# A change to a kernel

A Trainium2 kernel in Tile. Each change is traced through the code before it is run; then its result is given, and at the end why.

## The inputs

From the reference program:

~~~python
D_MODEL = 1024
BATCH = 1
SEQ = 1024
DEPTH = 1
DEC_BATCH = 8
DEC_SEQ = 1
PAST_LEN = 4096
PAGE_SIZE = 128
N_HEADS_A = 8
HEAD_DIM_A = 64
D_ATTN = N_HEADS_A * HEAD_DIM_A
DILATED_PATTERNS = ((128, 1), (512, 4), (2048, 16))
MAX_WINDOW = 2048
NUM_BUCKETS = 32
MAX_DISTANCE = 2048
N_HEADS_B = 16
HEAD_DIM_B = 64
D_INNER = N_HEADS_B * HEAD_DIM_B
N_SSM_GROUPS = 2
HEADS_PER_GROUP = N_HEADS_B // N_SSM_GROUPS
D_STATE = 128
CONV_WIDTH = 4
SSD_CHUNK = 128
D_XBC = D_INNER + 2 * N_SSM_GROUPS * D_STATE
D_MIX = D_ATTN + D_INNER
D_IN_PROJ = 3 * D_ATTN + D_INNER + D_XBC + N_HEADS_B
N_MEM = 256
N_HEADS_X = 4
HEAD_DIM_X = D_MODEL // N_HEADS_X
D_FF = ((8 * D_MODEL // 3 + 127) // 128) * 128
EPS = 1e-6
NEG_INF = -1e30
kernel_name = "hymba_dilated_ssd_macaron_step"
~~~

The reference program's inputs, by name, type and shape:

~~~text
x_prompt: float32 [1, 1024, 1024]
x_sample: float32 [8, 1, 1024]
cache_win_k: float32 [1, 8, 2048, 8, 64]
cache_win_v: float32 [1, 8, 2048, 8, 64]
cache_conv: float32 [1, 8, 3, 1536]
state_ssm: float32 [1, 8, 16, 64, 128]
cache_mem_k: float32 [1, 8, 256, 4, 256]
cache_mem_v: float32 [1, 8, 256, 4, 256]
mem_prompt: float32 [1, 256, 1024]
rel_bias: float32 [32, 8]
g_ffn1: float32 [1, 1024]
w1_gate: float32 [1, 1024, 2816]
w1_up: float32 [1, 1024, 2816]
w1_down: float32 [1, 2816, 1024]
g_mix: float32 [1, 1024]
w_in: float32 [1, 1024, 4112]
conv_w: float32 [1, 4, 1536]
conv_b: float32 [1, 1536]
dt_bias: float32 [1, 16]
a_log: float32 [1, 16]
d_skip: float32 [1, 16]
g_ssm: float32 [1, 1024]
w_out: float32 [1, 1536, 1024]
g_mem: float32 [1, 1024]
w_ck: float32 [1, 1024, 1024]
w_cv: float32 [1, 1024, 1024]
g_cross: float32 [1, 1024]
w_cq: float32 [1, 1024, 1024]
w_co: float32 [1, 1024, 1024]
g_ffn2: float32 [1, 1024]
w2_gate: float32 [1, 1024, 2816]
w2_up: float32 [1, 1024, 2816]
w2_down: float32 [1, 2816, 1024]
g_final: float32 [1024]
~~~

## The kernel

This version passes the check below. Parts that the changes do not touch are left out, as marked.

~~~python
import math
from contextlib import ExitStack, nullcontext
import numpy as np
import concourse.bass as bass
import concourse.tile as tile
from concourse import mybir
from concourse._compat import with_exitstack
F32 = mybir.dt.float32
F32R = mybir.dt.float32r
I32 = mybir.dt.int32
AF = mybir.ActivationFunctionType
OP = mybir.AluOpType
PSUM = bass.MemoryType.PSUM
DRAM = bass.MemoryType.DRAM
SEQ = 1024
NDEC = 8
T = SEQ + NDEC
DM = 1024
DFF = 2816
KD = DM // 128
EPS = 1e-6
NEG = -1e30
TGS = ((0, 344), (344, 344), (688, 344))
NTT = SEQ // 128
# ... lines 25 to 33 left out
def _shape_constants():
# ... lines 35 to 45 left out
    bd64 = ((r64 % 8)[:, None] == (np.arange(512) // 64)[None]).astype(np.float32)
    g64 = ((r64 // 8)[:, None] == np.arange(8)[None]).astype(np.float32)
    return {"hot": hot, "lnc": lncb, "bd64": bd64, "g64": g64}
@with_exitstack
def tile_step(ctx, tc, a, o, dbg=None):
# ... lines 51 to 54 left out
    dp = pool(name="scratch", bufs=1, space=DRAM)
    tp = pool(name="temps", bufs=2)
    rp = pool(name="rows", bufs=1)
    wp = pool(name="weights", bufs=3)
# ... lines 59 to 61 left out
    def A(name, dt=F32R):
        return ap.tile([128, T], dt, name=name, tag="A", bufs=16)
    def X(k, name="x", dt=F32):
        tag, bufs = (("x1", 4), ("x1", 4), ("x2", 2), ("x3", 2))[k // 2]
        return xp.tile([128, T], dt, name=name, tag=tag, bufs=bufs)
    def H(tag, name, dt=F32):
        return hp_.tile([128, 1040], dt, name=name, tag=tag, bufs=3)
    def tmp(name, tag=None, shape=(128, 344), dt=F32, bufs=None):
        return tp.tile(list(shape), dt, name=name, tag=tag or name, bufs=bufs)
    def sq_():
        return tmp("sq", bufs=4)
    def acc_():
        return tmp("acc", bufs=3)
    def tap(name, tiles, rows=128):
        if name in dbg:
            for i, t in enumerate(tiles):
                nc.sync.dma_start(dbg[name][i * rows:(i + 1) * rows], t)
    ip = cp.tile([128, 128], I32, name="ip")
    nc.gpsimd.iota(ip, pattern=[[1, 128]], base=0, channel_multiplier=-1)
    ident = cp.tile([128, 128], F32, name="ident")
    nc.vector.tensor_scalar(ident, ip, 0.0, None, op0=OP.is_equal)
# ... lines 83 to 86 left out
    one_g = cp.tile([128, 1], F32, name="one_g")
    nc.vector.memset(one_g, 1.0 / 512)
    st = {"weng": nc.vector}
    def boost():
        return tc.high_priority(offset=st["off"]) if st.get("off") else nullcontext()
    def phase(es, side="left", **pools):
        for key, bufs in pools.items():
            st["n"] = st.get("n", 0) + 1
            st[key] = es.enter_context(tc.tile_pool(name=f"{key}{st['n']}", bufs=bufs, side=side,
                                                    reuse_waits="tile"))
    pp = pool(name="psum", bufs=1, space=PSUM)
    def PD(name="pd"):
        return pp.tile([128, 512], F32, name=name, tag="d", bufs=3)
    def PT(name="pt"):
        return pp.tile([128, 4, 128], F32, name=name, tag="t", bufs=2)
    def PO(name="po"):
        return pp.tile([128, 512], F32, name=name, tag="o", bufs=1)
    flat = lambda p: p.rearrange("p a b -> p (a b)")
# ... lines 105 to 121 left out
    def gain(name, k):
        c = cols[name] + k
        return gv[:, c:c + 1]
    def rstd(out, ms):
        pn, n = out.shape
        v, y, w = (tmp(nm, shape=(128, 4), bufs=4)[:pn, :n] for nm in ("rs_v", "rs_y", "rs_w"))
        nc.vector.tensor_scalar(v, ms, EPS, None, op0=OP.add)
        nc.vector.tensor_scalar(w.bitcast(I32), v.bitcast(I32), 1, None, op0=OP.logical_shift_right)
        nc.vector.tensor_scalar(y.bitcast(I32), w.bitcast(I32), -1.0, float(0x5f3759df), op0=OP.mult, op1=OP.add)
        for i in range(3):
            nc.vector.scalar_tensor_tensor(w, y, -0.5, y, op0=OP.mult, op1=OP.mult)
            nc.vector.tensor_mul(w, w, v)
            nc.vector.scalar_tensor_tensor(out if i == 2 else y, w, 1.5, y, op0=OP.add, op1=OP.mult)
    QS = (0, 115, 229)
    def rstd_row(acc, one):
        p = PT("prow")
        pf = flat(p)
        for j, q in enumerate(QS):
            nc.tensor.matmul(pf[:115, 400 + j:401 + j], acc[:, q:q + 115], one, start=True, stop=True)
        c = tmp("rs_c", shape=(128, 4), bufs=4)
        rstd(c[:115, :3], pf[:115, 400:403])
        for j, q in enumerate(QS):
            nc.tensor.transpose(pf[:, q:q + 115], c[:115, j:j + 1].to_broadcast([115, 128]), ident[:115, :115])
        return pf[:, :344]
    def norm(g):
        return {"g": g, "xh": [A(f"xh{k}") for k in range(KD)], "xl": [A(f"xl{k}") for k in range(KD)],
                "acc": [acc_() for _ in TGS], "r": rp.tile([128, T], F32, name="r", tag="r")}
    def nstat(N, x, k, ti):
        t0, n = TGS[ti]
        s = slice(t0, t0 + n)
        acc = N["acc"][ti]
# ... lines 153 to 158 left out
    def nsplit(N, x, k, ti):
        t0, n = TGS[ti]
# ... lines 161 to 164 left out
    def wload(src, tags=("wh", "wl"), eng=None):
        with boost():
            own = tags[0] == "wh"
            raw = wp.tile([128, 1040], F32, name="wr", tag="wr", bufs=2)
            w = src.shape[1] * (src.shape[2] if len(src.shape) == 3 else 1)
            dst = raw[:, :w]
            if len(src.shape) == 3:
                dst = dst.rearrange("p (k c) -> p k c", c=src.shape[2])
            nc.sync.dma_start(dst, src)
            q = wp if own else st["dp"]
            hi = q.tile([128, 1024], F32R, name=tags[0], tag=tags[0], bufs=2 if own else 3)
            lo = q.tile([128, 1024], F32R, name=tags[1], tag=tags[1], bufs=2 if own else 3)
            nc.scalar.copy(hi[:, :w], raw[:, :w])
            e = eng or st["weng"]
            e.tensor_sub(lo[:, :w], raw[:, :w], hi[:, :w].bitcast(F32))
        return hi, lo
    def blk(W, k, n=128):
        return W[0][:, k * n:(k + 1) * n], W[1][:, k * n:(k + 1) * n]
    def dense(ps, prods):
        last, i = len(prods) * 3 - 1, 0
        for (wh, wl), (h, l) in prods:
            for w, v in ((wh, h), (wh, l), (wl, h)):
                nc.tensor.matmul(ps, w, v, start=i == 0, stop=i == last)
# ... lines 188 to 194 stand in the diff
            HH = {}
            for m in range(m0, m0 + c):
                G = first[0] if m == 0 else wload(cols_of(wg, m * 128))
                U = first[1] if m == 0 else wload(cols_of(wu, m * 128))
                hh, hl = H("ha", "hh", F32R)[:, :T], H("hb", "hl", F32R)[:, :T]
                HH[m] = (hh, hl)
                for t0, n in TGS:
                    s = slice(t0, t0 + n)
                    V = [(xh[k][:, s], xl[k][:, s]) for k in range(KD)]
                    pg = PD("pg")
                    dense(pg[:, :n], [(blk(G, k), V[k]) for k in range(KD)])
                    g1 = tmp("g1")
                    nc.vector.tensor_mul(g1, pg[:, :n], r[:, s])
                    nc.scalar.activation(g1, g1, AF.Silu)
                    pu = PD("pu")
                    dense(pu[:, :n], [(blk(U, k), V[k]) for k in range(KD)])
                    u1 = tmp("u1")
                    nc.vector.tensor_mul(u1, pu[:, :n], r[:, s])
# ... lines 213 to 218 stand in the diff
                s = slice(t0, t0 + n)
                for b in range(KD):
                    pd = PD("pd")
                    dense(pd[:, :n], [(blk(D[m], b), (HH[m][0][:, s], HH[m][1][:, s])) for m in range(m0, m0 + c)])
                    nc.vector.scalar_tensor_tensor(x[b][:, s], pd[:, :n], 0.5, x[b][:, s], op0=OP.mult, op1=OP.add)
                    if end:
                        fin(b, ti)
            m0 += c
# ... lines 227 to 232 stand in the diff
    r_scr = dp.tile([8, RP], F32, name="r_scr")
    u_scr = dp.tile([8, 128, RP], F32, name="u_scr")
    bd_scr = dp.tile([64, 385], F32, name="bd_scr")
    qd_scr = dp.tile([3, 8, 512], F32, name="qd_scr")
    sd_scr = dp.tile([8, 8], F32, name="sd_scr")
    dd_scr = dp.tile([32, 8], F32, name="dd_scr")
    bc_scr = dp.tile([2, 8, 256], F32, name="bc_scr")
    cq_scr = dp.tile([4, 8, 256], F32, name="cq_scr")
    mk_scr = dp.tile([DM, 256], F32, name="mk_scr")
    mv_scr = dp.tile([256, DM], F32, name="mv_scr")
    ph = ExitStack()
    phase(ph, dp=3)
    x = [X(k, f"x{k}") for k in range(KD)]
    N = norm("g_ffn1")
# ... lines 247 to 249 left out
    first = None
    for t3 in range(3):
        tiles = []
# ... lines 253 to 257 left out
        if t3 == 0:
            first = [wload(cols_of(a[w][0], 0)) for w in ("w1_gate", "w1_up")]
# ... lines 260 to 273 left out
        for t, n, xin in tiles:
            jk = st["dp"].tile([128, DM], F32, name="xjk", tag="dl")
# ... lines 276 to 281 left out
    hv = cp.tile([128, 2, 5, 6], F32, name="hv")
    gcv = gv[:, c0:c0 + 60].rearrange("p (i m) -> p i m", m=12)
    for g in range(2):
        for d, m, n in ((0, 4 * g, 4), (4, 8 + g, 1), (5, 10 + g, 1)):
            nc.vector.tensor_scalar(hv[:, g, :, d:d + n], gcv[:, :, m:m + n], 0.5, None, op0=OP.mult)
    rel = cp.tile([32, 8], F32, name="rel")
    nc.scalar.dma_start(rel, a["rel_bias"])
    for c in range(0, RP, 288):
        cs = slice(c, c + 288)
        hot, lnc, rb = acc_()[:32, :288], acc_()[:8, :288], sq_()[:8, :288]
        nc.scalar.dma_start(hot, a["hot"][:, cs])
        nc.scalar.dma_start(lnc, a["lnc"][:, cs])
# ... lines 294 to 296 left out
        nc.sync.dma_start(r_scr[:, cs], rb)
    for h in range(8):
        nc.sync.dma_start(u_scr[h], r_scr[h:h + 1].broadcast_to([128, RP]))
    rel8 = cp.tile([32, 8, 8], F32, name="rel8")
    nc.vector.tensor_copy(rel8, rel[:, None, :].to_broadcast([32, 8, 8]))
    for c, n in ((0, 192), (192, 193)):
        hot, rb = acc_()[:32, :n], sq_()[:64, :n]
        nc.scalar.dma_start(hot, a["hot"][:, RP + c:RP + c + n])
        p = PO("prb")
# ... lines 306 to 318 stand in the diff
    mx = ExitStack()
    phase(mx, mp=1)
    mp = st["mp"]
    st["weng"] = nc.gpsimd
    pre = ExitStack()
    def proj(N, W, evac, name="pj"):
        for t0, n in TGS:
            s = slice(t0, t0 + n)
            p = PD(name)
            dense(p[:, :n], [(blk(W, k), (N["xh"][k][:, s], N["xl"][k][:, s])) for k in range(KD)])
            with boost():
                evac(p[:, :n], s, n)
    r = M["r"]
    def qkv(hp):
        tag = "hb" if hp % 2 else "ha"
        q32, k32, v32 = (H(tag, nm)[:, :T] for nm in ("q32", "k32", "v32"))
        for i, (dst, sc) in enumerate(((q32, 0.125), (k32, 1.0), (v32, 1.0))):
            W = wload(cols_of(w_in, i * 512 + hp * 128))
            def ev(p, s, n, dst=dst, sc=sc):
                nc.vector.scalar_tensor_tensor(dst[:, s], p, sc, r[:, s], op0=OP.mult, op1=OP.mult)
            proj(M, W, ev, "pqkv")
        pd8 = PT("pd8")
        for i, v in enumerate((q32, k32, v32)):
            nc.tensor.transpose(pd8[:8, i], v[:, SEQ:T], ident)
        for i, n in ((0, 2), (2, 1)):
            c8 = acc_()[:8, :n * 128]
            nc.vector.tensor_copy(c8, flat(pd8)[:8, i * 128:(i + n) * 128])
# ... lines 346 to 361 stand in the diff
    wdt = pq.tile([128, KD, 16], F32, name="wdt")
    nc.sync.dma_start(wdt, cols_of(w_in, 4096, 16))
    wdr = pq.tile([128, KD, 32], F32R, name="wdr")
    nc.scalar.copy(wdr[:, :, 0:16], wdt)
    nc.vector.tensor_sub(wdr[:, :, 16:32], wdt, wdr[:, :, 0:16].bitcast(F32))
    dtb = pq.tile([128, 16], F32, name="dtb")
    nc.scalar.dma_start(dtb, a["dt_bias"].broadcast_to([128, 16]))
    alg = pq.tile([128, 16], F32, name="alg")
    nc.scalar.dma_start(alg, a["a_log"].broadcast_to([128, 16]))
    nal = mp.tile([128, 16], F32, name="nal")
    nc.scalar.activation(nal, alg, AF.Exp)
    nc.vector.tensor_scalar(nal, nal, -1.0, None, op0=OP.mult)
    dtk = mp.tile([128, 9, 16], F32, name="dtk")
    nc.vector.memset(dtk, 0.0)
    dfm = pq.tile([32, T], F32, name="dfm")
    for t0, n in TGS:
        s = slice(t0, t0 + n)
        p = PD("pdt")
        for i, v in enumerate(M["xh"] + M["xl"]):
            nc.tensor.matmul(p[:32, :n], wdr[:, i % KD, :], v[:, s], start=i == 0, stop=i == 2 * KD - 1)
# ... lines 382 to 396 left out
    nc.scalar.activation(e_, e_, AF.Exp, scale=-1.0)
# ... lines 398 to 433 left out
    at = ExitStack()
    phase(at, tq=1)
    tq = st["tq"]
    SL = lambda name, bufs, dt=F32: tq.tile([128, 1024], dt, name=name, tag=name, bufs=bufs)
    def attention(hp, q32, k32, v32):
# ... lines 439 to 454 left out
        for e in range(2):
# ... lines 456 to 469 left out
            for b in range(NTT):
# ... lines 471 to 479 left out
                nm = tmp("nm", shape=(128, 1), bufs=4)
# ... lines 481 to 485 left out
                th, tl = SL("th", 1, F32R), SL("tl", 1, F32R)
                for c in range(0, b + 1, 4):
# ... lines 488 to 492 left out
                    pf = flat(p)[:, :n * 128]
                    nc.scalar.copy(th[:, ss], pf)
                    nc.vector.tensor_sub(tl[:, ss], pf, th[:, ss].bitcast(F32))
# ... lines 496 to 498 left out
                for j in range(b + 1):
                    vc = slice(j * 128 + e * 64, j * 128 + e * 64 + 64)
                    kc = slice(j * 128, j * 128 + 128)
                    for i, (vv, tt) in enumerate(((vh, th), (vh, tl), (vl, th))):
                        nc.tensor.matmul(oc, vv[:, vc], tt[:, kc], start=j == 0 and i == 0, stop=j == b and i == 2)
                if b % 2:
                    og = acc_()[:64, :256]
                    nc.scalar.copy(og, po[:64, (b % 4 - 1) * 128:(b % 4 + 1) * 128])
                    nc.sync.dma_start(o_scr[h * 64:(h + 1) * 64, (b - 1) * 128:(b + 1) * 128], og)
    starts = []
    for hp in range(4):
        attention(hp, *heads[hp])
        starts.append(st["ps"])
        st["off"] = OFFA
        if hp < 3:
# ... lines 514 to 525 stand in the diff
    for i in range(2):
        nc.sync.dma_start(qk8[:8, i * 512:(i + 1) * 512], qd_scr[i])
    sd = tmp("sd", shape=(8, 8), bufs=1)
    nc.vector.tensor_mul(qk8[:8, :512], qk8[:8, :512], qk8[:8, 512:1024])
    nc.vector.tensor_reduce(sd, qk8[:8, :512].rearrange("b (h d) -> b h d", d=64), mybir.AxisListType.X, OP.add)
    nc.sync.dma_start(sd_scr, sd)
    def window(cache, b, j):
        dil = PATTERNS[j][1]
        return cache[0, b, 2048 - 128 * dil::dil].rearrange("p h d -> p (h d)")
    sc = mp.tile([128, 3, 64], F32, name="sc")
    hd = lambda t: t.rearrange("p (h d) -> p h d", d=64)
    for b in range(NDEC):
        ka, kb = H("hb", "ka"), H("hb", "kb")
        qb, k0, k12 = ka[:, :512], ka[:, 512:1024], kb[:, :1024]
        nc.sync.dma_start(qb, qd_scr[0, b:b + 1].broadcast_to([128, 512]))
        for j, dst in enumerate((k0, kb[:, :512], kb[:, 512:1024])):
# ... lines 542 to 545 left out
        nc.vector.tensor_reduce(sc[:, 0, b * 8:b * 8 + 8], hd(k0), mybir.AxisListType.X, OP.add)
# ... lines 547 to 559 left out
    nc.vector.tensor_scalar(nm64[:, 0:1], nm64[:, 0:1], -1.0, None, op0=OP.mult)
    nc.scalar.activation(S64, S64, AF.Exp, bias=nm64[:, 0:1], accum_out=nm64[:, 1:2])
    nc.vector.reciprocal(nm64[:, 1:2], nm64[:, 1:2])
    nc.vector.tensor_scalar(S64, S64, nm64[:, 1:2], None, op0=OP.mult)
    pz = [X(6, "pz"), X(7, "pz")]
    pzj = [t[:, i * 512:(i + 1) * 512].rearrange("p (b c) -> p b c", c=64) for t, i in ((pz[0], 0), (pz[0], 1), (pz[1], 0))]
    nc.vector.memset(pz[0][:, :1024], 0.0)
    nc.vector.memset(pz[1][:, :512], 0.0)
    p = PT("ppz")
    for j in range(3):
        nc.tensor.transpose(p[:, j, :64], S64[:, j * 128:(j + 1) * 128], ident[:64, :64])
    for j in range(3):
        diag = bass.AP(tensor=pzj[j].tensor, offset=pzj[j].offset, ap=[pzj[j].ap[0], [72, 8], [1, 8]])
        nc.vector.tensor_copy(diag, p[:, j, :64].rearrange("p (b h) -> p b h", h=8))
    g64 = cp.tile([64, 8], F32, name="g64")
    nc.scalar.dma_start(g64, a["g64"])
    gs = tmp("gs", shape=(64, 8), bufs=1)
    nc.vector.tensor_scalar(gs, g64, S64[:, 384:385], None, op0=OP.mult)
    p = PT("pgs")
    nc.tensor.transpose(p[:8, 0, :64], gs, ident[:64, :64])
    gsT = tmp("gsT", shape=(8, 64), bufs=1)
# ... lines 581 to 639 stand in the diff
                                                              ap=[[0, 64], [2, 8]]))
    hst = [None, None]
    b64 = lambda t, n=8: t[:, :, None].to_broadcast([128, n, 64])
    b128 = lambda t: t[:, None, :].to_broadcast([128, 8, 128])
    v8 = lambda t, n: t.rearrange("p (h n) -> p h n", n=n)
    def ssd(g, c):
        ck = slice(c * 128, (c + 1) * 128)
        B, C = xc[8 + g], xc[10 + g]
        hs = slice(g * 8, g * 8 + 8)
        bc = H("hb", "bc")[:, :1024]
        nc.sync.dma_start(bc, bass.AP(tensor=acs_scr.tensor, offset=acs_scr[c * 16 + g * 8].offset, ap=[[0, 128], [1, 1024]]))
        ac = acs[:, c, hs]
        E = sp.tile([128, 1024], F32, name="E", tag="E", bufs=2)
        for h in range(8):
            nc.scalar.activation(E[:, h * 128:(h + 1) * 128], bc[:, h * 128:(h + 1) * 128], AF.Relu, scale=-1.0,
                                 bias=ac[:, h:h + 1])
        nc.scalar.activation(E, E, AF.Exp, scale=-1.0)
        last = v8(bc, 128)[:, :, 127]
        dcy = tmp("dcy", shape=(128, 8), bufs=2)
# ... lines 659 to 686 left out
        py = PO("py")
        for j in range(4):
            for part in range(2 if c else 1):
                for e in range(2):
                    h = 2 * j + e
                    l = xd[j // 2][:, (h % 4) * 64:(h % 4 + 1) * 64] if part == 0 else hst[g][:, h * 64:(h + 1) * 64]
                    rr = E if part == 0 else bc
                    nc.tensor.matmul(py[e * 64:(e + 1) * 64, j * 128:(j + 1) * 128], l, rr[:, h * 128:(h + 1) * 128],
                                     start=part == 0, stop=part == 1 or not c, skip_group_check=True)
        for j in range(4):
            m = 4 * g + j
            nc.vector.scalar_tensor_tensor(xc[m][:, ck], xc[m][:, ck], dsk[:, m:m + 1], py[:, j * 128:(j + 1) * 128],
                                           op0=OP.mult, op1=OP.add)
        hn = sp.tile([128, 512], F32, name="hn", tag="hn", bufs=3)
# ... lines 701 to 703 left out
        else:
            nc.scalar.copy(hn, pst)
        hst[g] = hn
    def state_out(g):
        p = PT("phs")
        for j in range(4):
            nc.tensor.transpose(p[:, j], hst[g][:, j * 128:(j + 1) * 128], ident)
        sg = sp.tile([128, 1024], F32, name="hsg", tag="E", bufs=2)[:, :512].rearrange("p (j n) -> p j n", n=128)
        nc.scalar.copy(sg, p)
        st["late"] = nc.sync.dma_start(o[5][0, 0, g * 8:g * 8 + 8].rearrange("(j e) p n -> (e p) j n", e=2), sg).ins
# ... lines 714 to 735 stand in the diff
    cct = mp.tile([128, 6, NDEC, 3], F32, name="cct")
    ct = mp.tile([128, 6, NDEC], F32, name="ct")
    dtx = mp.tile([128, 4, NDEC], F32, name="dtx")
    yd = mp.tile([128, 4, NDEC], F32, name="yd")
    def dec_conv(g):
        cc_ = H("hb", "cch")[:24, :768]
        src = a["cache_conv"][0].rearrange("b i c -> (b i) c")
        for d, c, n in ((0, g * 512, 512), (512, 1024 + g * 128, 128), (640, 1280 + g * 128, 128)):
            nc.sync.dma_start(cc_[:, d:d + n], src[:, c:c + n])
        pf = flat(PT("pcc"))
        for m in range(6):
            nc.tensor.transpose(pf[:, m * 24:(m + 1) * 24], cc_[:, m * 128:(m + 1) * 128], ident[:24, :24])
        nc.vector.tensor_copy(cct.rearrange("p m b i -> p (m b i)"), pf[:, :144])
        wb = lambda i: hv[:, g, i, :, None].to_broadcast([128, 6, NDEC])
        xd = xcd[:, g]
        nc.vector.tensor_mul(xd, rawd[:, g], wb(4))
# ... lines 752 to 761 left out
        bcT = sq_()[:8, :256]
        nc.vector.tensor_copy(bcT, flat(p)[:8, :256])
        nc.sync.dma_start(bc_scr[g], bcT)
    def dec_ssm(g, b0):
        sv = H("hb", "sv")[:, :1024].rearrange("p (b j n) -> p b j n", b=2, n=128)
        hs = slice(g * 8, g * 8 + 8)
        for u in range(2):
            b = b0 + u
            nc.sync.dma_start(sv[:, u], a["state_ssm"][0, b, hs].rearrange("(j e) p n -> (e p) j n", e=2))
            bb = acc_()[:, :256]
            nc.sync.dma_start(bb, bc_scr[g, b:b + 1].broadcast_to([128, 256]))
            for j in range(4):
                t1 = tmp("t1", shape=(128, 128), bufs=2)
                nc.vector.tensor_scalar(t1, bb[:, :128], dtx[:, j, b:b + 1], None, op0=OP.mult)
                nc.vector.scalar_tensor_tensor(sv[:, u, j], sv[:, u, j], ddb[:, 1, g * 4 + j, b:b + 1], t1,
                                               op0=OP.mult, op1=OP.add)
                nc.vector.tensor_tensor_reduce(t1, sv[:, u, j], bb[:, 128:], 1.0, 0.0, OP.mult, OP.add, yd[:, j, b:b + 1])
            nc.sync.dma_start(o[11][0, b, hs].rearrange("(j e) p n -> (e p) j n", e=2), sv[:, u])
    def dec_out(g):
        nc.vector.tensor_mul(dtx, xcd[:, g, 0:4], dsk[:, g * 4:g * 4 + 4, None].to_broadcast([128, 4, NDEC]))
# ... lines 782 to 913 stand in the diff
        for m in range(KD):
            nsplit(N, x, m, ti)
    tap("x2", x)
    sp_.close()
    mx.close()
    w_cq, w_co = a["w_cq"][0], a["w_co"][0]
    r = N["r"]
    cc = ExitStack()
    phase(cc, cq=1)
    cq = st["cq"]
    acts = [None] * KD
    for h in range(4):
        qh = [H("ha", "qh", F32R)[:, :T] for _ in range(2)]
        ql = [H("hb", "ql", F32R)[:, :T] for _ in range(2)]
        cqd = cq.tile([8, 256], F32, name="cqd", tag="cqd", bufs=2)
        for d in range(2):
            W = wload(cols_of(w_cq, h * 256 + d * 128))
            def ev(p, s, n, d=d):
                q = tmp("g1")
                nc.vector.scalar_tensor_tensor(q, p, 1.0 / 16, r[:, s], op0=OP.mult, op1=OP.mult)
# ... lines 934 to 969 left out
        for mt in range(2):
# ... lines 971 to 976 left out
        nc.scalar.activation(S8, pf, AF.Exp, bias=nm8[:, 0:1], accum_out=nm8[:, 1:2])
# ... lines 978 to 982 left out
        for mt in range(2):
            nc.tensor.transpose(p[:, mt, :8], S8[:, mt * 128:(mt + 1) * 128], ident[:8, :8])
        for mt in range(2):
# ... lines 986 to 988 left out
        for b0 in (0, 4):
            for mt in range(2):
                vt = cached(a["cache_mem_v"], b0, mt)
# ... lines 992 to 1003 left out
        else:
            for d in range(2):
                h_, l_ = (t[:, SEQ:T] for t in acts[6 + d])
                nc.scalar.copy(h_, p[:, d, :8])
                nc.vector.tensor_sub(l_, p[:, d, :8], h_.bitcast(F32))
        for hf in range(2):
            pr = X(4, "cpr")[:, :1024].rearrange("p (j m) -> p j m", m=256)
            for tt in range(2):
# ... lines 1012 to 1019 left out
                nm = tmp("cnm", shape=(128, 2), bufs=4)
# ... lines 1021 to 1028 left out
            th = X(0, "cth", F32R)[:, :1024].rearrange("p (m t) -> p m t", t=512)
# ... lines 1030 to 1036 left out
            for d in range(2):
# ... lines 1038 to 1044 left out
                cs = slice(hf * 512, (hf + 1) * 512)
# ... lines 1046 to 1050 left out
                else:
                    h_, l_ = (t[:, cs] for t in acts[6 + d])
# ... lines 1053 to 1055 left out
    first = wload(cols_of(w_co, 0))
# ... lines 1057 to 1059 left out
    for k in range(6):
        ot = wp.tile([128, 1040], F32, name="cot", tag="wr", bufs=2)[:, :T]
        nc.sync.dma_start(ot, co_scr[k * 128:(k + 1) * 128])
        acts[k] = h_, l_ = A("coh"), A("col")
        nc.scalar.copy(h_, ot)
        nc.vector.tensor_sub(l_, ot, h_.bitcast(F32))
    N = norm("g_ffn2")
    for m in range(KD):
        W = first if m == 0 else wload(cols_of(w_co, m * 128))
        for ti, (t0, n) in enumerate(TGS):
# ... lines 1070 to 1076 left out
    first = [wload(cols_of(a[w][0], 0)) for w in ("w2_gate", "w2_up")]
    for ti in range(3):
# ... lines 1079 to 1081 left out
    phase(ph, dp=3)
# ... lines 1083 to 1085 left out
    def fin2(b, ti):
        t0, n = TG3[ti]
        s = slice(t0, t0 + n)
        if b == 0:
            sqs[ti] = ap.tile([128, T], F32, name="fsq", tag="A", bufs=16)
        acc = sqs[ti][:, :n]
# ... lines 1092 to 1136 left out
def kernel(**inputs):
# ... lines 1138 to 1148 left out
    for i, (shape, dtype) in enumerate(_OUTS):
        outs.append(nc.dram_tensor(f"out_{i}_dram", shape, mybir.dt.from_np(np.dtype(dtype)), kind="ExternalOutput").ap())
# ... lines 1151 to 1154 left out
~~~

## The check

Each version is built for the chip and then run in the instruction-level simulator with its race detector on. The run must end, and the outputs must be finite and agree with the reference within bounds. A version can fail by a data race, a semaphore race, a deadlock, NaN or inf, wrong values, a read of memory that it has not written, or a refusal by the build. The simulator fills memory that was never written with NaN and refuses most reads of bytes that still belong to an earlier tile. Tile gives a tile its slot at its first write; tiles of one tag take their slots in the order in which the code first writes them, while other ready work may be reordered; a deadlock over slots is found when the kernel is built.

## Change 1, to the kernel above

~~~diff
--- before.py
+++ after.py
@@ -188,7 +188,7 @@
                 i += 1
     def cols_of(w, c, n=128):
         return w.rearrange("(k p) n -> p k n", p=128)[:, :, c:c + n]
-    def ffn(x, N, wg, wu, wd, first, fin, chunks=(3, 3, 3, 3, 3, 3, 2, 2), last_tgs=TGS):
+    def ffn(x, N, wg, wu, wd, first, fin, chunks=(3, 3, 3, 3, 3, 3, 2, 2), last_tgs=TGS, mid=None):
         m0 = 0
         xh, xl, r = N["xh"], N["xl"], N["r"]
         for c in chunks:
@@ -213,6 +213,8 @@
                     nc.vector.tensor_mul(u1, u1, g1)
                     nc.scalar.copy(hh[:, s], u1)
                     nc.vector.tensor_sub(hl[:, s], u1, hh[:, s].bitcast(F32))
+                if mid:
+                    mid(m)
             D = {m: wload(wd[m * 128:(m + 1) * 128], ("dh", "dl")) for m in range(m0, m0 + c)}
             end = m0 + c == DFF // 128
             for ti, (t0, n) in enumerate(last_tgs if end else TGS):
@@ -227,6 +229,7 @@
     x_scr = dp.tile([DM, T], F32, name="x_scr")
     x2_scr = dp.tile([DM, T], F32, name="x2_scr")
     z_scr = dp.tile([DM, T], F32, name="z_scr")
+    xbc_scr = dp.tile([1536, SEQ], F32, name="xbc_scr")
     o_scr = dp.tile([512, T], F32, name="o_scr")
     co_scr = dp.tile([768, T], F32, name="co_scr")
     acs_scr = dp.tile([128, 128], F32, name="acs_scr")
@@ -306,13 +309,74 @@
         nc.tensor.matmul(p[:64, :n], rel8.rearrange("p b h -> p (b h)"), hot, start=True, stop=True)
         nc.scalar.copy(rb, p[:64, :n])
         nc.sync.dma_start(bd_scr[:, c:c + n], rb)
+    mT = [st["dp"].tile([128, 1024], F32R, name="mT", tag=tag).rearrange("p (k m) -> p k m", m=256)
+          for tag in ("dh", "dh", "dl", "dl")]
+    mTh, mTl = (lambda k: mT[k // 4][:, k % 4]), (lambda k: mT[2 + k // 4][:, k % 4])
+    for t in range(2):
+        mt = H("hb" if t else "ha", "mt")[:, :DM]
+        nc.sync.dma_start(mt, a["mem_prompt"][0, t * 128:(t + 1) * 128])
+        ms, rm = tmp("ms", shape=(128, 1), bufs=2), tmp("rm", shape=(128, 1), bufs=2)
+        jk = st["dp"].tile([128, DM], F32, name="mjk", tag="dl")
+        nc.scalar.activation(jk, mt, AF.Square, scale=1.0 / 32, accum_out=ms)
+        rstd(rm, ms)
+        nc.vector.tensor_scalar(mt, mt, rm, None, op0=OP.mult)
+        for hf in range(2):
+            p = PT("pmt")
+            for j in range(4):
+                k = hf * 4 + j
+                nc.tensor.transpose(p[:, j], mt[:, k * 128:(k + 1) * 128], ident)
+            for j in range(4):
+                k = hf * 4 + j
+                d = slice(t * 128, (t + 1) * 128)
+                nc.scalar.activation(mTh(k)[:, d], p[:, j], AF.Copy, scale=gain("g_mem", k))
+                nc.vector.scalar_tensor_tensor(mTl(k)[:, d], p[:, j], gain("g_mem", k), mTh(k)[:, d].bitcast(F32),
+                                               op0=OP.mult, op1=OP.subtract)
+    w_ck, w_cv = a["w_ck"][0], a["w_cv"][0]
+    def mem_k(m):
+        W = wload(cols_of(w_ck, m * 128))
+        p = PD("pmk")
+        dense(p[:, :256], [(blk(W, k), (mTh(k), mTl(k))) for k in range(KD)])
+        mk32 = sq_()[:, :256]
+        nc.scalar.copy(mk32, p[:, :256])
+        nc.sync.dma_start(mk_scr[m * 128:(m + 1) * 128], mk32)
+        p = PT("pmkt")
+        for t in range(2):
+            nc.tensor.transpose(p[:, t], mk32[:, t * 128:(t + 1) * 128], ident)
+        mkt = acc_()[:, :256]
+        nc.scalar.copy(mkt, flat(p)[:, :256])
+        nc.sync.dma_start(o[6][0, 0].rearrange("(t p) h d -> p t (h d)", p=128)[:, :, m * 128:(m + 1) * 128],
+                          mkt.rearrange("p (t d) -> p t d", d=128))
+    def mem_v(q4):
+        Ws = [wload(w_cv[i * 512:(i + 1) * 512].rearrange("(k p) n -> p k n", p=128)[:, :, q4 * 256:(q4 + 1) * 256])
+              for i in range(2)]
+        for t in range(2):
+            p = PD("pmv")
+            i = 0
+            for k in range(KD):
+                wh_, wl_ = blk(Ws[k // 4], k % 4, 256)
+                mh_, ml_ = mTh(k)[:, t * 128:(t + 1) * 128], mTl(k)[:, t * 128:(t + 1) * 128]
+                for l_, r_ in ((mh_, wh_), (mh_, wl_), (ml_, wh_)):
+                    nc.tensor.matmul(p[:, :256], l_, r_, start=i == 0, stop=i == 23)
+                    i += 1
+            mv32 = sq_()[:, :256]
+            nc.scalar.copy(mv32, p[:, :256])
+            rows, cs = slice(t * 128, (t + 1) * 128), slice(q4 * 256, (q4 + 1) * 256)
+            nc.sync.dma_start(o[7][0, 0].rearrange("m h d -> m (h d)")[rows, cs], mv32)
+            nc.sync.dma_start(mv_scr[rows, cs], mv32)
+    def mid1(m):
+        if m == 0:
+            for i in range(KD):
+                mem_k(i)
+        if m == 1:
+            for i in range(4):
+                mem_v(i)
     M = norm("g_mix")
     def fin1(b, ti):
         nsplit(M, x, b, ti)
         nstat(M, x, b, ti)
         if ti == 2:
             nc.sync.dma_start(x_scr[b * 128:(b + 1) * 128], x[b])
-    ffn(x, N, a["w1_gate"][0], a["w1_up"][0], a["w1_down"][0], first, fin1)
+    ffn(x, N, a["w1_gate"][0], a["w1_up"][0], a["w1_down"][0], first, fin1, mid=mid1)
     tap("x1", x)
     ph.close()
     w_in = a["w_in"][0]
@@ -346,16 +410,37 @@
             nc.sync.dma_start(qd_scr[i:i + n, :, hp * 128:(hp + 1) * 128].rearrange("i b c -> b i c"),
                               c8.rearrange("b (i c) -> b i c", c=128))
         return q32, k32, v32
-    def z_block(m):
-        W = wload(cols_of(w_in, 1536 + m * 128))
+    rawd = mp.tile([128, 2, 6, NDEC], F32, name="rawd")
+    def conv_block(m):
+        W = wload(cols_of(w_in, 2560 + m * 128))
+        gg, mi = (m // 4, m % 4) if m < 8 else (m % 2, 4 + (m >= 10))
+        hw = lambda i: hv[:, gg, i + 1, mi:mi + 1]
+        prev = [None]
         def ev(p, s, n):
-            zr = tmp("g1")
-            nc.vector.scalar_tensor_tensor(zr, p, 0.5, r[:, s], op0=OP.mult, op1=OP.mult)
-            th = tmp("u1")
-            nc.scalar.activation(th, zr, AF.Tanh)
-            nc.vector.scalar_tensor_tensor(th, th, 1.0, zr, op0=OP.add, op1=OP.mult)
-            nc.sync.dma_start(z_scr[m * 128:(m + 1) * 128, s], th)
-        proj(M, W, ev, "pzz")
+            raw = tq.tile([128, 347], F32, name="xr", tag="xr", bufs=2)
+            if s.start:
+                nc.vector.tensor_copy(raw[:, 0:3], prev[0][:, 344:347])
+            else:
+                nc.vector.memset(raw[:, 0:3], 0.0)
+            prev[0] = raw
+            nc.vector.tensor_mul(raw[:, 3:347], p, r[:, s])
+            c = min(n, SEQ - s.start)
+            cv, th = tmp("g1")[:, :c], tmp("u1")[:, :c]
+            nc.scalar.activation(cv, raw[:, 3:3 + c], AF.Identity, scale=hw(3), bias=hv[:, gg, 0, mi:mi + 1])
+            for i in range(3):
+                nc.vector.scalar_tensor_tensor(cv, raw[:, i:i + c], hw(i), cv, op0=OP.mult, op1=OP.add)
+            nc.scalar.activation(th, cv, AF.Tanh)
+            nc.vector.scalar_tensor_tensor(cv, th, 1.0, cv, op0=OP.add, op1=OP.mult)
+            nc.sync.dma_start(xbc_scr[m * 128:(m + 1) * 128, s.start:s.start + c], cv)
+            if c < n:
+                nc.vector.tensor_copy(rawd[:, gg, mi], raw[:, 3 + c:3 + n])
+                q = PD("pcv")
+                nc.tensor.transpose(q[:11, :128], raw[:, c:c + 11], ident)
+                cvo = tq.tile([16, 128], F32, name="cvo", tag="cvo", bufs=2)[:11]
+                nc.scalar.copy(cvo, q[:11, :128])
+                nc.sync.dma_start(o[4][0, 0][:, m * 128:(m + 1) * 128], cvo[0:3])
+                nc.sync.dma_start(o[10][0, :, 2, m * 128:(m + 1) * 128], cvo[3:11])
+        proj(M, W, ev, "pxbc")
     heads = {0: qkv(0)}
     phase(pre, pq=1)
     pq = st["pq"]
@@ -514,12 +599,15 @@
             heads[hp + 1] = qkv(hp + 1)
         st["off"] = 0
     st["off"] = OFFA
-    for hp, ms in ((1, (0, 1)), (2, (2, 3, 4)), (3, (5, 6, 7))):
+    for hp, ms in ((0, (8, 10)), (1, (0, 1)), (2, (2, 3, 9)), (3, (11, 4, 5, 6, 7))):
         with tc.issue_after(starts[hp]):
             for m in ms:
-                z_block(m)
+                conv_block(m)
     st["off"] = 0
     at.close()
+    sp_ = ExitStack()
+    phase(sp_, sp=1)
+    sp = st["sp"]
     for i, out in ((1, o[8]), (2, o[9])):
         nc.sync.dma_start(out[0, :, 0].rearrange("b h d -> b (h d)"), qd_scr[i])
     qk8 = H("hb", "qk8")
@@ -581,59 +669,42 @@
     nc.vector.tensor_copy(gsT, p[:8, 0, :64])
     v8_ = H("hb", "v8")
     nc.sync.dma_start(v8_[:8, :512], qd_scr[2])
-    pod = pp.tile([128, 1024], F32, name="pod", tag="S", bufs=1)
-    nc.tensor.matmul(pod[:64, :512], gsT, v8_[:8, :512], start=True, stop=False)
-    for i in range(12):
-        vt = H("hb", "vt")
+    pod = PD("pod")
+    nc.tensor.matmul(pod[:64], gsT, v8_[:8, :512], start=True, stop=False)
+    def pod_step(i):
+        vt = X(4, "vt")
         for u in range(2):
             b, j = divmod(i * 2 + u, 3)
             vs = vt[:, u * 512:(u + 1) * 512]
             nc.sync.dma_start(vs, window(a["cache_win_v"], b, j))
-            nc.tensor.matmul(pod[:64, :512], pzj[j][:, b], vs, start=False, stop=i * 2 + u == 23)
-    bo = H("hb", "bo")
-    bd64, od = bo[:64, :512], bo[:64, 512:1024]
-    nc.sync.dma_start(bd64, a["bd64"])
-    nc.vector.tensor_mul(od, pod[:64, :512], bd64)
-    p = PT("pod2")
-    for hp in range(4):
-        nc.tensor.matmul(p[:, hp, :8], od[:, hp * 128:(hp + 1) * 128], g64, start=True, stop=True)
-    odT = tmp("odT", shape=(128, 4, 8), bufs=1)
-    nc.vector.tensor_copy(odT, p[:, :, :8])
-    for hp in range(4):
-        nc.sync.dma_start(o_scr[hp * 128:(hp + 1) * 128, SEQ:T], odT[:, hp])
-    sp_ = ExitStack()
-    phase(sp_, sp=1)
-    sp = st["sp"]
+            nc.tensor.matmul(pod[:64], pzj[j][:, b], vs, start=False, stop=i * 2 + u == 23)
+    def pod_end():
+        bo = H("hb", "bo")
+        bd64, od = bo[:64, :512], bo[:64, 512:1024]
+        nc.sync.dma_start(bd64, a["bd64"])
+        nc.vector.tensor_mul(od, pod[:64], bd64)
+        p = PT("pod2")
+        for hp in range(4):
+            nc.tensor.matmul(p[:, hp, :8], od[:, hp * 128:(hp + 1) * 128], g64, start=True, stop=True)
+        odT = tmp("odT", shape=(128, 4, 8), bufs=1)
+        nc.vector.tensor_copy(odT, p[:, :, :8])
+        for hp in range(4):
+            nc.sync.dma_start(o_scr[hp * 128:(hp + 1) * 128, SEQ:T], odT[:, hp])
     xc = [None] * 12
-    rawd = mp.tile([128, 2, 6, NDEC], F32, name="rawd")
+    NS = 4
     xcd = mp.tile([128, 2, 6, NDEC], F32, name="xcd")
-    def conv_block(m):
-        W = wload(cols_of(w_in, 2560 + m * 128))
-        gg, mi = (m // 4, m % 4) if m < 8 else (m % 2, 4 + (m >= 10))
-        raw = H("ha", "raw")[:, :3 + T]
-        nc.vector.memset(raw[:, 0:3], 0.0)
+    def conv_in(m):
+        xm = xc[m] = X(m, f"xs{m}") if m < 8 else sp.tile([128, T], F32, name=f"bc{m}", tag="bc4", bufs=3)
+        nc.sync.dma_start(xm[:, :SEQ], xbc_scr[m * 128:(m + 1) * 128])
+    def z_block(m):
+        W = wload(cols_of(w_in, 1536 + m * 128))
         def ev(p, s, n):
-            nc.vector.tensor_mul(raw[:, s.start + 3:s.stop + 3], p, r[:, s])
-        proj(M, W, ev, "pxbc")
-        with boost():
-            nc.vector.tensor_copy(rawd[:, gg, mi], raw[:, 3 + SEQ:3 + T])
-            p = PD("pcv")
-            nc.tensor.transpose(p[:11, :128], raw[:, SEQ:SEQ + 11], ident)
-            cvo = sq_()[:11, :128]
-            nc.scalar.copy(cvo, p[:11, :128])
-            nc.sync.dma_start(o[4][0, 0][:, m * 128:(m + 1) * 128], cvo[0:3])
-            nc.sync.dma_start(o[10][0, :, 2, m * 128:(m + 1) * 128], cvo[3:11])
-            xm = xc[m] = X(m, f"xs{m}") if m < 8 else sp.tile([128, T], F32, name=f"bc{m}", tag="bc4", bufs=4)
-            cv = xm[:, :SEQ]
-            hw = lambda i: hv[:, gg, i + 1, mi:mi + 1]
-            nc.scalar.activation(cv, raw[:, 3:3 + SEQ], AF.Identity, scale=hw(3), bias=hv[:, gg, 0, mi:mi + 1])
-            for i in range(3):
-                nc.vector.scalar_tensor_tensor(cv, raw[:, i:i + SEQ], hw(i), cv, op0=OP.mult, op1=OP.add)
-            for c in (0, 344, 688):
-                n = min(344, SEQ - c)
-                th = sq_()[:, :n]
-                nc.scalar.activation(th, cv[:, c:c + n], AF.Tanh)
-                nc.vector.scalar_tensor_tensor(cv[:, c:c + n], th, 1.0, cv[:, c:c + n], op0=OP.add, op1=OP.mult)
+            zr, th = sq_(), sq_()
+            nc.vector.scalar_tensor_tensor(zr, p, 0.5, r[:, s], op0=OP.mult, op1=OP.mult)
+            nc.scalar.activation(th, zr, AF.Tanh)
+            nc.vector.scalar_tensor_tensor(th, th, 1.0, zr, op0=OP.add, op1=OP.mult)
+            nc.sync.dma_start(z_scr[m * 128:(m + 1) * 128, s], th)
+        proj(M, W, ev, "pzz")
     dsk = mp.tile([128, 8], F32, name="dsk")
     for e in range(2):
         nc.scalar.dma_start(dsk[e * 64:(e + 1) * 64], bass.AP(tensor=a["d_skip"].tensor, offset=a["d_skip"].offset + e,
@@ -714,22 +785,24 @@
     def gate(g, ti):
         t0, n = TGS[ti]
         s = slice(t0, t0 + n)
-        acc = None
-        for j in range(4):
-            m = 4 * g + j
-            zt = acc_()
-            nc.sync.dma_start(zt, z_scr[m * 128:(m + 1) * 128, s])
-            nc.gpsimd.tensor_mul(xc[m][:, s], xc[m][:, s], zt)
-            q = sq_()
-            nc.scalar.activation(q, xc[m][:, s], AF.Square)
-            if j:
-                nc.gpsimd.tensor_add(acc, acc, q)
-            else:
-                acc = q
-        rg = rstd_row(acc, one_g)
-        for j in range(4):
-            m = 4 * g + j
-            nc.vector.tensor_mul(xc[m][:, s], xc[m][:, s], rg)
+        zs = []
+        for u in range(2):
+            zt = (sp.tile([128, 1024], F32, name="zt", tag="E", bufs=2) if g and ti == 2 else H("ha", "zt"))[:, :2 * n].rearrange("p (j t) -> p j t", t=n)
+            m = 4 * g + 2 * u
+            nc.sync.dma_start(zt, z_scr[m * 128:(m + 2) * 128, s].rearrange("(j p) t -> p j t", p=128))
+            for j in range(2):
+                e = nc.vector if g and j else nc.gpsimd
+                e.tensor_mul(xc[m + j][:, s], xc[m + j][:, s], zt[:, j])
+                nc.scalar.activation(zt[:, j], xc[m + j][:, s], AF.Square)
+            zs.append(zt)
+        nc.gpsimd.tensor_add(zs[0], zs[0], zs[1])
+        acc = zs[0][:, 0]
+        nc.gpsimd.tensor_add(acc, acc, zs[0][:, 1])
+        nc.scalar.copy(rg[g][:, s], rstd_row(acc, one_g))
+    def gate_split(g, ti):
+        t0, n = TGS[ti]
+        s = slice(t0, t0 + n)
+        for m in range(4 * g, 4 * g + 4):
             nc.scalar.activation(yh[m][:, s], xc[m][:, s], AF.Copy, scale=gain("g_ssm", m))
             nc.vector.scalar_tensor_tensor(yl[m][:, s], xc[m][:, s], gain("g_ssm", m), yh[m][:, s].bitcast(F32),
                                            op0=OP.mult, op1=OP.subtract)
@@ -782,132 +855,95 @@
         nc.vector.tensor_add(yd, yd, dtx)
         for j in range(4):
             nc.vector.tensor_copy(xc[4 * g + j][:, SEQ:T], yd[:, j])
-    yh, yl = [None] * 8, [None] * 8
+    yh, yl, rg = [None] * 8, [None] * 8, [None] * 2
     for m in (8, 10, 0, 1, 2, 3):
-        conv_block(m)
+        conv_in(m)
+    PB = ((0, 1, 2, 3), (4, 5, 6), (7, 8, 9), (10, 11))
     dec_conv(0)
     for c in range(NTT):
+        if c < len(PB):
+            for i in PB[c]:
+                pod_step(i)
         ssd(0, c)
+        if c == len(PB) - 1:
+            pod_end()
         if c % 2:
             dec_ssm(0, c - 1)
     dec_out(0)
     state_out(0)
+    for m in (9, 11, 4, 5, 6, 7):
+        conv_in(m)
     st["off"] = OFFB
-    for m in (9, 11, 4, 5, 6, 7):
-        conv_block(m)
+    for m in range(4):
+        z_block(m)
     st["off"] = 0
-    nc.sync.dma_start(o[10][0, :, 0:2], a["cache_conv"][0, :, 1:3])
-    mts = []
-    for t in range(2):
-        mt = wp.tile([128, 1040], F32, name="mt", tag="wr", bufs=2)[:, :DM]
-        nc.sync.dma_start(mt, a["mem_prompt"][0, t * 128:(t + 1) * 128])
-        ms, rm = tmp("ms", shape=(128, 3), bufs=2), tmp("rm", shape=(128, 1), bufs=2)
-        for hf in range(2):
-            nc.scalar.activation(PD("pjk"), mt[:, hf * 512:(hf + 1) * 512], AF.Square, scale=1.0 / 32, accum_out=ms[:, hf:hf + 1])
-        nc.vector.tensor_add(ms[:, 2:3], ms[:, 0:1], ms[:, 1:2])
-        rstd(rm, ms[:, 2:3])
-        nc.vector.tensor_scalar(mt, mt, rm, None, op0=OP.mult)
-        mts.append(mt)
-    mT = [A("mT", F32R)[:, :1024].rearrange("p (k m) -> p k m", m=256) for _ in range(4)]
-    mTh, mTl = (lambda k: mT[k // 4][:, k % 4]), (lambda k: mT[2 + k // 4][:, k % 4])
-    for t, mt in enumerate(mts):
-        for hf in range(2):
-            p = PD("pmt").rearrange("p (a b) -> p a b", b=128)
-            for j in range(4):
-                k = hf * 4 + j
-                nc.tensor.transpose(p[:, j], mt[:, k * 128:(k + 1) * 128], ident)
-            for j in range(4):
-                k = hf * 4 + j
-                d = slice(t * 128, (t + 1) * 128)
-                nc.scalar.activation(mTh(k)[:, d], p[:, j], AF.Copy, scale=gain("g_mem", k))
-                nc.vector.scalar_tensor_tensor(mTl(k)[:, d], p[:, j], gain("g_mem", k), mTh(k)[:, d].bitcast(F32),
-                                               op0=OP.mult, op1=OP.subtract)
-    mw = A("mw", F32)
-    nc.vector.memset(mw[:, 1024:T], 0.0)
-    mws = [0]
-    def mslot():
-        mws[0] = (mws[0] + 1) % 4
-        return mw[:, mws[0] * 256:mws[0] * 256 + 256]
     dec_conv(1)
-    for m in range(8):
-        yh[m], yl[m] = A(f"yh{m}"), A(f"yl{m}")
+    rg[0] = sp.tile([128, T], F32, name="rg0", tag="rg0", bufs=1)
+    big = lambda nm: sp.tile([128, T], F32R, name=nm, tag="bc4", bufs=3)
+    rg[1] = big("rg1").bitcast(F32)
+    GA = {1: (0, 0), 3: (0, 1), 5: (0, 2), 6: (1, 0), 7: (1, 1)}
     for c in range(NTT):
+        if c == NS:
+            for m in range(4, 8):
+                z_block(m)
         ssd(1, c)
-        if c == 1:
-            gate(0, 0)
-        if c == 3:
-            gate(0, 1)
-            gate(1, 0)
-        if c == 5:
-            gate(0, 2)
-            gate(1, 1)
         if c % 2 == 0:
             dec_ssm(1, c)
+        if c in GA:
+            gate(*GA[c])
+        if c == 5:
+            oh, ol = [], []
+            for k in range(4):
+                ot = H("ha", "ot")[:, :T]
+                nc.sync.dma_start(ot, o_scr[k * 128:(k + 1) * 128])
+                h_, l_ = A("oh"), A("ol")
+                nc.scalar.copy(h_, ot)
+                nc.vector.tensor_sub(l_, ot, h_.bitcast(F32))
+                oh.append(h_)
+                ol.append(l_)
+            for m in range(4):
+                yh[m], yl[m] = A(f"yh{m}"), A(f"yl{m}")
+            for ti in range(3):
+                gate_split(0, ti)
     dec_out(1)
     state_out(1)
-    gate(1, 2)
-    tap("ygn", xc[:8])
-    w_ck, w_cv = a["w_ck"][0], a["w_cv"][0]
-    for m in range(KD):
-        W = wload(cols_of(w_ck, m * 128))
-        p = PD("pmk")
-        dense(p[:, :256], [(blk(W, k), (mTh(k), mTl(k))) for k in range(KD)])
-        mk32 = mslot()
-        nc.scalar.copy(mk32, p[:, :256])
-        nc.sync.dma_start(mk_scr[m * 128:(m + 1) * 128], mk32)
-        p = PD("pmkt").rearrange("p (a b) -> p a b", b=128)
-        for t in range(2):
-            nc.tensor.transpose(p[:, t], mk32[:, t * 128:(t + 1) * 128], ident)
-        mkt = mslot()
-        nc.scalar.copy(mkt, flat(p)[:, :256])
-        nc.sync.dma_start(o[6][0, 0].rearrange("(t p) h d -> p t (h d)", p=128)[:, :, m * 128:(m + 1) * 128],
-                          mkt.rearrange("p (t d) -> p t d", d=128))
-    for q4 in range(4):
-        Ws = [wload(w_cv[i * 512:(i + 1) * 512].rearrange("(k p) n -> p k n", p=128)[:, :, q4 * 256:(q4 + 1) * 256])
-              for i in range(2)]
-        for t in range(2):
-            p = PD("pmv")
-            i = 0
-            for k in range(KD):
-                wh_, wl_ = blk(Ws[k // 4], k % 4, 256)
-                mh_, ml_ = mTh(k)[:, t * 128:(t + 1) * 128], mTl(k)[:, t * 128:(t + 1) * 128]
-                for l_, r_ in ((mh_, wh_), (mh_, wl_), (ml_, wh_)):
-                    nc.tensor.matmul(p[:, :256], l_, r_, start=i == 0, stop=i == 23)
-                    i += 1
-            mv32 = mslot()
-            nc.scalar.copy(mv32, p[:, :256])
-            rows, cs = slice(t * 128, (t + 1) * 128), slice(q4 * 256, (q4 + 1) * 256)
-            nc.sync.dma_start(o[7][0, 0].rearrange("m h d -> m (h d)")[rows, cs], mv32)
-            nc.sync.dma_start(mv_scr[rows, cs], mv32)
+    nc.sync.dma_start(o[10][0, :, 0:2], a["cache_conv"][0, :, 1:3])
     w_out = a["w_out"][0]
-    def wout(m):
-        return (wload(w_out[:512].rearrange("(k p) n -> p k n", p=128)[:, :, m * 128:(m + 1) * 128]),
-                wload(w_out[512:].rearrange("(k p) n -> p k n", p=128)[:, :, m * 128:(m + 1) * 128]))
-    first = wout(0)
-    x = [X(k, f"x{k}") for k in range(KD)]
-    for k in range(KD):
-        nc.sync.dma_start(x[k], x_scr[k * 128:(k + 1) * 128])
-    oh, ol = [], []
-    for k in range(4):
-        ot = wp.tile([128, 1040], F32, name="ot", tag="wr", bufs=2)[:, :T]
-        with tc.issue_after(st["late"]):
-            nc.sync.dma_start(ot, o_scr[k * 128:(k + 1) * 128])
-        tap(f"o{k}", [ot])
-        h_, l_ = (H(tag, nm, F32R)[:, :T] if k < 3 else sp.tile([128, T], F32R, name=nm, tag="bc4", bufs=4)
-                  for nm, tag in (("oh", "ha"), ("ol", "hb")))
-        nc.scalar.copy(h_, ot)
-        nc.vector.tensor_sub(l_, ot, h_.bitcast(F32))
-        oh.append(h_)
-        ol.append(l_)
-    acts = list(zip(oh + yh, ol + yl))
+    x = [None] * KD
+    def wout_a(m):
+        W = wload(w_out[:1024].rearrange("(k p) n -> p k n", p=128)[:, :, m * 128:(m + 1) * 128])
+        x[m] = X(m, f"x{m}")
+        nc.sync.dma_start(x[m], x_scr[m * 128:(m + 1) * 128])
+        for t0, n in TGS:
+            s = slice(t0, t0 + n)
+            p = PD("pwo")
+            dense(p[:, :n], [(blk(W, k), (oh[k][:, s], ol[k][:, s])) for k in range(4)])
+            nc.vector.tensor_add(x[m][:, s], x[m][:, s], p[:, :n])
+            p = PD("pwa")
+            dense(p[:, :n], [(blk(W, 4 + k), (yh[k][:, s], yl[k][:, s])) for k in range(4)])
+            t_ = sq_()
+            nc.vector.tensor_mul(t_, p[:, :n], rg[0][:, s])
+            nc.gpsimd.tensor_add(x[m][:, s], x[m][:, s], t_)
+    for m in range(4):
+        wout_a(m)
+    for m in range(4, 8):
+        yh[m], yl[m] = (H(tag, nm, F32R)[:, :T] if m < 7 else big(nm) for nm, tag in (("yh", "ha"), ("yl", "hb")))
+    for ti in range(3):
+        if ti == 2:
+            gate(1, ti)
+        gate_split(1, ti)
+    for m in range(4, 8):
+        wout_a(m)
     N = norm("g_cross")
     for m in range(KD):
-        W0, W1 = first if m == 0 else wout(m)
+        W = wload(w_out[1024:].rearrange("(k p) n -> p k n", p=128)[:, :, m * 128:(m + 1) * 128])
         for ti, (t0, n) in enumerate(TGS):
             s = slice(t0, t0 + n)
-            p = PD("pwo")
-            dense(p[:, :n], [(blk(W0, k) if k < 4 else blk(W1, k - 4), (acts[k][0][:, s], acts[k][1][:, s])) for k in range(12)])
-            nc.vector.tensor_add(x[m][:, s], x[m][:, s], p[:, :n])
+            p = PD("pwb")
+            dense(p[:, :n], [(blk(W, k), (yh[4 + k][:, s], yl[4 + k][:, s])) for k in range(4)])
+            t_ = sq_()
+            nc.vector.tensor_mul(t_, p[:, :n], rg[1][:, s])
+            nc.vector.tensor_add(x[m][:, s], x[m][:, s], t_)
             nstat(N, x, m, ti)
         nc.sync.dma_start(x2_scr[m * 128:(m + 1) * 128], x[m])
     for ti in range(3):
~~~

### Trace

1. The hunks, in order.
 - `ffn`: optional `mid(m)` after each up/gate block.
 - `xbc_scr`: new DRAM tile, 1536 x 1024.
 - Memory keys/values: moved from the ssd phase into ffn1. `mT` sits in `dp` tags `dh`/`dl`, `mjk` in `dl`, `mt` in `ha`/`hb`; results go through `sq`/`acc`.
 - `conv_block` moves into attention, with new `tq` tags `xr` (2) and `cvo` (2). `rawd` is created earlier and the call list is new.
 - `sp_` opens earlier. `pod` goes from tag `S` to `d`, and `vt` from `hb` to `X(4)`.
 - `conv_in` reads `xbc_scr`; `z_block` moves later with `sq` temps; `bc4` drops from 4 to 3 and `rg0` is added.
 - `gate` is rewritten with `gate_split`. The output projection is split into `wout_a` and a second half, scaled by `rg`.

2. `dh`/`dl` slots (3 each). Could `mjk` and `mT` lock the tag? In the memory code the first writes to `dl` are: `jk` of t=0, `mT[2]` (hf=0, k 0..3), `mT[3]` (hf=1), then `jk` of t=1. The first `jk` has no reader and is released after its write, so the fourth tile takes its slot. In `dh` only `mT[0]` and `mT[1]` are live.
 The first chunk's D wants three of each tag. `D = {m: wload(...)}` stands after m=0,1,2, while the last `mT` readers are `mem_v` in `mid1(1)`. D[0] can take the third slot; D[1] waits on matmuls that do not need D. No cycle.

3. `mid1` contents. `first` holds both `wh` slots at m=0, and `mid(0)` comes after their matmuls for all three TGS, so `mem_k` gets slots in order. `mem_v` needs two weight tiles at once, and `wh`/`wl` have two. A `w_cv` tile is 4 x 256 = 1024 columns, which fits. `mk32` and `mkt` are 256 of 344 columns.
 Does `mkt` meet the `acc` tiles of `M = norm("g_mix")`? Those are first written in `fin1` at the last chunk, so `mkt` comes before them and is released. `mid` defaults to None for the second ffn. The removed `mw` tile has no remaining user.

4. `conv_block` by columns. The trips have s.start 0, 344, 688.
 - Trip 0: `memset(raw[:, 0:3])`, then `raw[:, 3:347]` is written; c=344.
 - Trip 1: the head is copied from `prev[0][:, 344:347]`, times 341..343. Correct.
 - Trip 2: c = min(344, 336) = 336. The taps read `raw[:, i:i+336]`, ending at column 338, all written.
 Decode columns are `raw[:, 339:347]`, eight of them. The transpose takes `raw[:, 336:347]`: times 1021..1023 plus eight decode rows, so `cvo[0:3]` and `cvo[3:11]` are right.
 With two `xr` slots, trip 2 reuses trip 0's buffer. Its readers are trip 0's taps and the trip 1 head copy, none depending on trip 2.

5. Is every block covered? (8,10), (0,1), (2,3,9), (11,4,5,6,7) is all twelve. `xbc_scr` columns 0:344, 344:688, 688:1024 fill each row that `conv_in` reads. `hv` and `rawd` exist before the calls, and `tq` is live until `at.close()`. `starts` has four entries, so `starts[0]` is valid. `r` is still `M["r"]`.
 The `tq` growth is 2*1408 + 2*512 = 3840 bytes. Total SBUF use in that phase cannot be formed, since the attention tiles are partly left out.

6. `pod` in tag `d`. It holds one of three `d` banks from the `gsT` matmul until `pod_end` after `ssd(0,3)`. Does anything before `pod_end` require all three at once? `dec_conv(0)` shows PT; the middle of `ssd` is left out. Other PD users are short-lived and can use the two free slots, since slots come from a free pool at first write.
 The accumulation group stays open in its own 2 KiB bank. The Trainium skill's PSUM page says a `first_mm` clears only the bank it writes, so other groups do not disturb it.
 `PB` covers 4+3+3+2 = 12 steps; `stop` falls at index 23.

7. X slots. `pz` holds both `x3` slots until step 11 at c=3. `vt` rotates in the two `x2` slots. `conv_in` of 4..7 follows g=0, after both are free. The first `conv_in` calls use `x1` (four slots for m=0..3) and `bc4`. No wait points backward.

8. `bc4` with three slots. bc8 and bc10 take two and bc9 the third; bc11 takes a slot freed after group 0. `rg1` is first written at c=6 in `gate(1,0)` and takes the other freed one. yh7 and yl7 need bc9 and bc11, released after `ssd(1,7)`; their first writes are in `gate_split(1,0)`, later in code. `rg1` lives through the last projection, so three are live at the end. It fits exactly.

9. A slots (16). M's xh/xl fill all sixteen, and their last readers are `z_block(4..7)` at c=4. At c=5 oh/ol (8) and yh/yl 0..3 (8) are written: sixteen again. N's xh/xl are written by `nsplit` after both projections. Closed by the order `c == NS` before `c == 5`.

10. `gate` order. Group 0 stages run at c=1,3,5 on finished xc. `gate(1,0)` at c=6 touches columns 0:344, and ssd has written chunks 0..6 (0:896). `gate(1,1)` at c=7 needs up to 688. `gate(1,2)` needs decode columns, written by `dec_out(1)` just before.
 z rows 0..3 are stored before the loop, 4..7 at c=4. `zt` width is 2*344 = 688 of 1040 or 1024.
 When yh4..6/yl4..6 hold all of `ha`/`hb`, `gate(1,2)` needs a buffer: `if g and ti == 2` takes `E`, two slots, after `state_out(1)`. No deadlock.

11. Arithmetic and engines. Squares of four blocks sum as (zs0+zs1), then its two halves, with `one_g` = 1/512. `rstd_row` broadcasts over 128 partitions, so scaling the product by `rg[:, s]` per token equals normalising the operand. `w_out[:1024]` holds attention rows 0..511 and group 0; `w_out[1024:]` has four blocks for group 1.
 GpSimd only sees SBUF (xc, zt, x, t_); the PSUM row is moved by `nc.scalar.copy`. Each vector instruction has at most one PSUM tensor input.

12. `wout_a`. x 0..3 reuse the `x1` slots after `gate_split(0, ...)` read xc 0..3. x 4..7 come after `gate_split(1, 2)`. `o_scr` decode columns are stored in `pod_end` during group 0, read at c=5 of group 1. `x_scr` was written in `fin1`.

13. Weighing. Slot counts in `bc4`, A and `ha`/`hb` are tight but close exactly, and no new read lacks a writer. The riskiest new access is `rg1` and yh7/yl7 sharing the three `bc4` slots, closed by `ssd(1,7)` preceding `gate_split(1, ti)`. What remains open is space in the attention phase and PD use in unseen ssd lines. The forecast is a pass.

Verdict before the run: it passes the check (chance of passing: 77 in 100).

### Result

The version passed the check.

## Why change 1 passed

A near version deadlocked:

~~~text
DeadlockException: Deadlock detected!
Tile x4_16227 (needed by I-16228, InstDMACopy from kernel.py::910) is waiting for a slot of tag 'x2' of pool 'resid' (bufs=2); all of that tag's slots are held by xs4_13977, xs5_13979.
Tile x6_16423 (needed by I-16424, InstDMACopy from kernel.py::910) is waiting for a slot of tag 'x3' of pool 'resid' (bufs=2); all of that tag's slots are held by xs6_13981, xs7_13983.
Tile zt_16129 (needed by I-16130, InstDMACopy from kernel.py::792) is waiting for a slot of tag 'ha' of pool 'hidden' (bufs=3); all of that tag's slots are held by yh_16074, yh_16076, yh_16078.
[cut]
~~~

From that version to this one (the hunks that bear on the fault; 2 others are left out):

~~~diff
--- before.py
+++ after.py
@@ -788,9 +788,10 @@
         zs = []
         for u in range(2):
-            zt = H("ha", "zt")[:, :2 * n].rearrange("p (j t) -> p j t", t=n)
+            zt = (sp.tile([128, 1024], F32, name="zt", tag="E", bufs=2) if g and ti == 2 else H("ha", "zt"))[:, :2 * n].rearrange("p (j t) -> p j t", t=n)
             m = 4 * g + 2 * u
             nc.sync.dma_start(zt, z_scr[m * 128:(m + 2) * 128, s].rearrange("(j p) t -> p j t", p=128))
             for j in range(2):
-                nc.gpsimd.tensor_mul(xc[m + j][:, s], xc[m + j][:, s], zt[:, j])
+                e = nc.vector if g and j else nc.gpsimd
+                e.tensor_mul(xc[m + j][:, s], xc[m + j][:, s], zt[:, j])
                 nc.scalar.activation(zt[:, j], xc[m + j][:, s], AF.Square)
             zs.append(zt)
@@ -799,4 +800,7 @@
         nc.gpsimd.tensor_add(acc, acc, zs[0][:, 1])
         nc.scalar.copy(rg[g][:, s], rstd_row(acc, one_g))
+    def gate_split(g, ti):
+        t0, n = TGS[ti]
+        s = slice(t0, t0 + n)
         for m in range(4 * g, 4 * g + 4):
             nc.scalar.activation(yh[m][:, s], xc[m][:, s], AF.Copy, scale=gain("g_ssm", m))
@@ -875,4 +879,8 @@
     st["off"] = 0
     dec_conv(1)
+    rg[0] = sp.tile([128, T], F32, name="rg0", tag="rg0", bufs=1)
+    big = lambda nm: sp.tile([128, T], F32R, name=nm, tag="bc4", bufs=3)
+    rg[1] = big("rg1").bitcast(F32)
+    GA = {1: (0, 0), 3: (0, 1), 5: (0, 2), 6: (1, 0), 7: (1, 1)}
     for c in range(NTT):
         if c == NS:
@@ -882,26 +890,24 @@
         if c % 2 == 0:
             dec_ssm(1, c)
-    if NS >= NTT:
-        for m in range(4, 8):
-            z_block(m)
+        if c in GA:
+            gate(*GA[c])
+        if c == 5:
+            oh, ol = [], []
+            for k in range(4):
+                ot = H("ha", "ot")[:, :T]
+                nc.sync.dma_start(ot, o_scr[k * 128:(k + 1) * 128])
+                h_, l_ = A("oh"), A("ol")
+                nc.scalar.copy(h_, ot)
+                nc.vector.tensor_sub(l_, ot, h_.bitcast(F32))
+                oh.append(h_)
+                ol.append(l_)
+            for m in range(4):
+                yh[m], yl[m] = A(f"yh{m}"), A(f"yl{m}")
+            for ti in range(3):
+                gate_split(0, ti)
     dec_out(1)
     state_out(1)
     nc.sync.dma_start(o[10][0, :, 0:2], a["cache_conv"][0, :, 1:3])
     w_out = a["w_out"][0]
-    big = lambda nm: sp.tile([128, T], F32R, name=nm, tag="bc4", bufs=3)
-    rg[0] = sp.tile([128, T], F32, name="rg0", tag="rg0", bufs=1)
-    for m in range(4):
-        yh[m], yl[m] = A(f"yh{m}"), A(f"yl{m}")
-    for ti in range(3):
-        gate(0, ti)
-    oh, ol = [], []
-    for k in range(4):
-        ot = wp.tile([128, 1040], F32, name="ot", tag="wr", bufs=2)[:, :T]
-        nc.sync.dma_start(ot, o_scr[k * 128:(k + 1) * 128])
-        h_, l_ = A("oh"), A("ol")
-        nc.scalar.copy(h_, ot)
-        nc.vector.tensor_sub(l_, ot, h_.bitcast(F32))
-        oh.append(h_)
-        ol.append(l_)
     x = [None] * KD
     def wout_a(m):
@@ -923,7 +929,8 @@
     for m in range(4, 8):
         yh[m], yl[m] = (H(tag, nm, F32R)[:, :T] if m < 7 else big(nm) for nm, tag in (("yh", "ha"), ("yl", "hb")))
-    rg[1] = big("rg1").bitcast(F32)
     for ti in range(3):
-        gate(1, ti)
+        if ti == 2:
+            gate(1, ti)
+        gate_split(1, ti)
     for m in range(4, 8):
         wout_a(m)
~~~

The weakest place is tag `ha` (three slots) near the end. `yh[4]`, `yh[5]` and `yh[6]` take all three at their first write in `gate_split(1, 0)`. They stay there until the second projection's `dense` calls with `yh[4 + k]`. Any later `H("ha", ...)` that those calls depend on can never get a slot.

The near version did this. Its one loop ran `gate(1, ti)`, which allocated `zt` from `ha` and then wrote the splits. By the message, `zt_16129` waits for `ha` while `yh_16074, yh_16076, yh_16078` hold it; this is likely the second trip. The gate could not finish, so `xs4` to `xs7` kept the `x2` and `x3` slots and `x4` and `x6` waited.

The passing version separates statistics from splits. `GA` runs `gate(1, 0)` at c=6 and `gate(1, 1)` at c=7, before any `yh[4..6]` is written. `gate(1, 2)` cannot join them in the loop, because its columns 688:1032 include the decode part, which `dec_out(1)` writes after the loop; as placed, it still follows two splits. For that call `if g and ti == 2` takes `zt` from tag `E`, whose two slots suffice for its two `zt` tiles after `state_out(1)`.

The rule comes from the setting and the message: a tile takes its slot at first write, and a cycle over slots is found when the kernel is built.

On a chip. No chip run of this version is shown, and a pass in the simulator leaves that open.

The trace in hindsight. The forecast was right. Step 10 decided it: it saw `ha` and `hb` full and closed the case with the `E` branch and its two slots. One phrase in it is false: dec_out(1) "just before" `gate(1,2)`. Between them stand `state_out(1)`, four `wout_a` calls and two `gate_split(1, ...)` calls; the order claimed still holds. Step 13 named `bc4` the riskiest place, but the near run broke in `ha`; the `bc4` count of three itself recounts correctly. Steps 5 and 6 left open space in the attention phase and the `d` slots during unseen `ssd` lines; the passing build and run settle both for this version.

To carry over. When long-lived tiles come to fill every slot of a tag, check each later temporary of that tag that their last readers depend on: unless the tag gets another slot or one of those tiles moves to another tag, it must be first written before them or come from another tag.
